# A change to a kernel

A Trainium2 kernel in raw Bass. Each change is traced through the code before it is run; then its result is given, and at the end why.

## The inputs

From the reference program:

~~~python
D_MODEL = 1024
BATCH = 1
SEQ = 1024
DEPTH = 1
DEC_BATCH = 8
DEC_SEQ = 8
PAST_LEN = 4096
PAGE_SIZE = 128
HEAD_DIM = 64
DILATED_GROUPS = ((128, 1), (512, 4), (2048, 16))
N_GROUPS = 3
H_A = 4
H_B = 4
D_A = N_GROUPS * H_A * HEAD_DIM
D_A_OUT = H_A * HEAD_DIM
D_B = H_B * HEAD_DIM
D_FF = 2816
CONV_W = 3
ROPE_THETA = 10000.0
EPS = 1e-6
Q_BLOCK = 128
SB_BIAS_INIT = -8.0
D_IN = 3 * D_A + 3 * D_B + 2 * D_MODEL
SPLITS = (D_A, 2 * D_A, 3 * D_A, 3 * D_A + D_B, 3 * D_A + 2 * D_B, 3 * D_A + 3 * D_B)
kernel_name = "hybrid_dilated_stickbreak_decoder_step"
_drawn_inputs = setup_inputs
def setup_inputs(seed: int = 0) -> dict:
    key = jax.random.key(seed)
    ks = jax.random.split(key, 24)
    f32 = jnp.float32
    def nrm(k, shape, scale):
        return jax.random.normal(k, shape, f32) * scale
    n_pages = PAST_LEN // PAGE_SIZE
    n_used = DEC_BATCH * n_pages
    n_pool = n_used + max(1, n_used // 4)
    perm = jax.random.permutation(ks[0], n_pool)
    page_table = perm[:n_used].reshape(DEC_BATCH, n_pages).astype(jnp.int32)
    win = [min(w, PAST_LEN) for (w, _) in DILATED_GROUPS]
    return {
        "x_prompt": nrm(ks[1], (BATCH, SEQ, D_MODEL), 1.0),
        "x_sample": nrm(ks[2], (DEC_BATCH, DEC_SEQ, D_MODEL), 1.0),
        "cache_kva1": nrm(ks[3], (DEPTH, DEC_BATCH, win[0], 2, H_A, HEAD_DIM), 1.0),
        "cache_kva2": nrm(ks[4], (DEPTH, DEC_BATCH, win[1], 2, H_A, HEAD_DIM), 1.0),
        "cache_kva3": nrm(ks[5], (DEPTH, DEC_BATCH, win[2], 2, H_A, HEAD_DIM), 1.0),
        "cache_kvb": nrm(ks[6], (DEPTH, n_pool, PAGE_SIZE, 2, H_B, HEAD_DIM), 1.0),
        "cache_conv": nrm(ks[7], (DEPTH, DEC_BATCH, CONV_W - 1, 2 * D_FF), 1.0),
        "page_table": page_table,
        "norm1_g": 1.0 + nrm(ks[8], (DEPTH, D_MODEL), 0.02),
        "w_in": nrm(ks[9], (DEPTH, D_MODEL, D_IN), D_MODEL ** -0.5),
        "b_gate": nrm(ks[10], (DEPTH, 2 * D_MODEL), 0.02),
        "w_proj_a": nrm(ks[11], (DEPTH, D_A_OUT, D_MODEL), D_A_OUT ** -0.5),
        "w_proj_b": nrm(ks[12], (DEPTH, D_B, D_MODEL), D_B ** -0.5),
        "w_o": nrm(ks[13], (DEPTH, D_MODEL, D_MODEL), D_MODEL ** -0.5),
        "norm2_g": 1.0 + nrm(ks[14], (DEPTH, D_MODEL), 0.02),
        "w_up": nrm(ks[15], (DEPTH, D_MODEL, 2 * D_FF), D_MODEL ** -0.5),
        "conv_w": nrm(ks[16], (DEPTH, CONV_W, 2 * D_FF), CONV_W ** -0.5),
        "conv_b": nrm(ks[17], (DEPTH, 2 * D_FF), 0.02),
        "w_down": nrm(ks[18], (DEPTH, D_FF, D_MODEL), D_FF ** -0.5),
        "sb_bias": SB_BIAS_INIT + nrm(ks[20], (DEPTH, H_B), 0.1),
        "norm_f_g": 1.0 + nrm(ks[19], (D_MODEL,), 0.02),
    }
def setup_inputs(seed=0):
    import zlib
    import numpy as np
    out = dict(_drawn_inputs(seed))
    spreads = {}
    factors = {'cache_kvb': 25.984,
     'norm1_g': 2.986,
     'b_gate': 8.0,
     'w_proj_b': 26.384,
     'norm2_g': 2.781,
     'conv_b': 3.682,
     'sb_bias': 64.0,
     'norm_f_g': 8.059}
    for name, (base, spread) in spreads.items():
        noise = np.random.default_rng([zlib.crc32(name.encode()), seed]).standard_normal(out[name].shape)
        drawn = base * np.exp(spread * noise) if base else spread * noise
        out[name] = __import__('jax').numpy.asarray(drawn.astype(out[name].dtype))
    for name, factor in factors.items():
        out[name] = (out[name] * factor).astype(out[name].dtype)
    return out
~~~

## The kernel

This version passes the check below. Parts that the changes do not touch are left out, as marked.

~~~python
from contextlib import ExitStack, contextmanager
import concourse.bass as bass
import numpy as np
from concourse import mybir
F32 = mybir.dt.float32
F32R = mybir.dt.float32r
I32 = mybir.dt.int32
ALU = mybir.AluOpType
ACT = mybir.ActivationFunctionType
AX = mybir.AxisListType
ds = bass.ds
P = 128
D = 1024
KD = D // P
SEQ = 1024
QT = SEQ // P
NB = 8
NS = 8
SROWS = NB * NS
ROWS = SEQ + SROWS
RT = QT + 1
HD = 64
PAST = 4096
PAGE = 128
PAGES = PAST // PAGE
# ... lines 26 to 29 left out
WCH = 512
# ... lines 31 to 33 left out
SLOTS = 4
Z_MAX = 41.0
SCALE = HD ** -0.5
# ... lines 37 to 41 left out
ROWCHUNKS = ((0, CHUNK), (CHUNK, 2 * CHUNK), (2 * CHUNK, ROWS))
FRONT = 2 * CHUNK
def past_wait(eng, K):
    eng.sem_inc(K["passed"], 1)
def rows_of(t):
    return SROWS if isinstance(t, int) and t == QT else P
def tile_rows(t):
    return ds(t * P, rows_of(t))
# ... lines 50 to 56 stand in the diff
    cos, sin = np.cos(ang), np.sin(ang)
    cos = np.concatenate([cos, cos], 1).astype(np.float32).reshape(RT, P, HD).transpose(1, 0, 2)
    sin = np.concatenate([-sin, sin], 1).astype(np.float32).reshape(RT, P, HD).transpose(1, 0, 2)
    a = np.arange(P)
    query, key = a[:, None], a[None, :]
    mask = np.where(np.stack([key >= query, key <= query, (key <= query) & (key // 64 == query // 64)], 1), 0.0, BIG).astype(np.float32)
    q = np.arange(P) % NS
    group, column = a // (4 * NS), a % (4 * NS)
    dec = np.full((P, 4 * P), BIG, np.float32)
# ... lines 66 to 70 left out
    for g, dil in enumerate(DILATIONS):
        delta = q[:, None] - np.arange(NS)[None, :]
        c0 = 3 * P + 4 * NS + NS * g
        dec[:, c0:c0 + NS] = np.where((delta >= 0) & (delta % dil == 0) & (group[:, None] == 0), 0.0, dec[:, c0:c0 + NS])
    later = (a[:, None] >= a[None, :]).astype(np.float32)
    strict = np.where(a[:, None] < a[None, :], 0.0, BIG).astype(np.float32)
    strict01 = (a[:, None] < a[None, :]).astype(np.float32)
    b, j = np.arange(SROWS)[:, None] // NS, np.arange(SROWS)[:, None] % NS
    col = np.arange(NB * 4 * NS)[None, :]
    own = np.zeros((P, NB * 4 * NS), np.float32)
    own[:SROWS] = (b == col // (4 * NS)) & (j < col % NS)
    same = column[:, None] == column[None, :]
    after = (same & (group[:, None] > group[None, :])).astype(np.float32)
    fold = (column[:, None] == np.arange(4 * NS)[None, :]).astype(np.float32)
    c = np.ascontiguousarray
    return {
        "ident": np.eye(P, dtype=np.float32), "later": later, "ones": np.ones((P, P), np.float32),
        "own01": own, "own": np.where(own > 0, 0.0, BIG).astype(np.float32),
        "strict": strict, "strict01": strict01,
        "cos": c(cos).reshape(P, RT * HD), "sin": c(sin).reshape(P, RT * HD),
        "maskp": mask.reshape(P, 3 * P), "maskd": dec, "after": after, "every": same.astype(np.float32), "fold": fold,
    }
class Store:
    def __init__(self, nc, ctx, stage):
        self.nc, self.ctx, self.stage, self.sems = nc, ctx, stage, []
    def sb(self, name, shape, dt=F32):
        return self.ctx.enter_context(self.nc.sbuf_tensor(f"{self.stage}_{name}", shape, dt))
    def psum(self, name, cols):
        return self.ctx.enter_context(self.nc.psum_tensor(f"{self.stage}_{name}", [P, cols], F32))
    def sem(self, name):
        self.sems.append(self.nc.alloc_semaphore(f"{self.stage}_{name}"))
        return self.sems[-1]
# ... lines 103 to 109 left out
def front_stage(nc, K, a, o, hT_hi, hT_lo, zs, gs, copied):
    with stage(nc, "fr") as s:
        w_in, b_gate = a["w_in"], a["b_gate"]
        XS = 3
        work = s.sb("work", [P, (XS + 2) * D])
        xt = work[:, 0:XS * D].rearrange("p (u d) -> p u d", u=XS)
        xn = work[:, XS * D:(XS + 2) * D].rearrange("p (u d) -> p u d", u=2)
        gt = work[:, 0:2 * ROWS].rearrange("p (u r) -> p u r", u=2)
        gain = s.sb("gain", [P, D])
        ss, var, std, r, t1, t2, rstd = (s.sb(n, [P, RT]) for n in ("ss", "var", "std", "r", "t1", "t2", "rstd"))
        cos_t, sin_t = s.sb("cos", [P, RT * HD]), s.sb("sin", [P, RT * HD])
        raw = s.sb("raw", [P, 2, KD, WCH])
        w_hi, w_lo = s.sb("w_hi", [P, 2, KD, WCH], F32R), s.sb("w_lo", [P, 2, KD, WCH], F32R)
# ... lines 123 to 128 stand in the diff
        gbank = [ps[:, 0:1536], ps[:, 1536:3072]]
        x_in, gain_in, rope_in, bg_in = [s.sem(f"x_in{i}") for i in range(XS)], s.sem("gain_in"), s.sem("rope_in"), s.sem("bg_in")
        first_in, raw_in = [s.sem(f"first_in{i}") for i in range(4)], [s.sem(f"raw_in{i}") for i in range(2)]
# ... lines 132 to 137 stand in the diff
        g_stored = [s.sem(f"g_stored{i}") for i in range(2)]
        PLAIN, ROPED, NG = 3, 3, 2 * D // WCH
        NZ = PLAIN + ROPED
# ... lines 141 to 146 stand in the diff
            def load_x(t):
                n = rows_of(t)
                if t >= XS:
                    sp.wait_ge(xn_ready, t - XS + 1)
                sp.dma_start(xt[0:n, t % XS, :], a["x"][t * P:t * P + n, :]).then_inc(x_in[t % XS], 16)
            load_x(0)
            sp.dma_start(gain[:, :], a["norm1_g"].partition_broadcast(P)).then_inc(gain_in, 16)
            load_x(1)
            load_x(2)
            sp.dma_start(cos_t[:, :], a["cos"]).then_inc(rope_in, 16)
            sp.dma_start(sin_t[:, :], a["sin"]).then_inc(rope_in, 16)
            load_x(3)
# ... lines 159 to 177 stand in the diff
        def _(pool):
            for i in range(4):
                pool.dma_start(raw[:, 0, 2 * i:2 * i + 2, :], w_view[:, 2 * i:2 * i + 2, column[0]:column[0] + WCH]).then_inc(first_in[i], 16)
            pool.dma_start(bg[:, :], b_gate).then_inc(bg_in, 16)
# ... lines 182 to 187 stand in the diff
        def _(act):
            def square(t):
                n = rows_of(t)
                act.wait_ge(x_in[t % XS], 16 * (t // XS + 1))
                if t >= 2:
                    act.wait_ge(tp_ready, t - 1)
                act.activation(xn[0:n, t % 2, :], xt[0:n, t % XS, :], ACT.Square, accum_out=ss[0:n, t:t + 1]).then_inc(ss_ready, 1)
            def root(t):
                act.wait_ge(var_ready, t + 1)
                act.activation(std[:, t:t + 1], var[:, t:t + 1], ACT.Sqrt).then_inc(std_ready, 1)
            def h_head(t):
                n, u = rows_of(t), t % 2
                act.wait_ge(tp_ready, t + 1)
# ... lines 201 to 206 stand in the diff
            def head(p):
# ... lines 208 to 218 stand in the diff
            root(0)
            first_head(0)
            square(1)
            first_head(1)
            root(1)
            h_head(0)
            first_head(2)
# ... lines 226 to 229 left out
            for t in range(RT):
                if t + 3 < RT:
                    square(t + 3)
                if t + 2 < RT:
                    h_head(t + 2)
                if t + 3 < RT:
                    root(t + 3)
                copy(0, t)
# ... lines 238 to 247 stand in the diff
            act.wait_ge(bg_in, 16)
            for c in range(NG):
                for j in range(4):
                    g = c * 4 + j
                    act.wait_ge(g_ready, g + 1)
                    if g >= 2:
                        act.wait_ge(g_stored[g % 2], 16 * (g // 2))
                    act.activation(pieces(gt[:, g % 2, 0:FRONT]), front(gbank[g % 2]), ACT.Sigmoid,
                                   bias=bg[:, g:g + 1]).then_inc(g_done, 1)
                    act.activation(gt[:, g % 2, FRONT:ROWS], back(gbank[g % 2]), ACT.Sigmoid,
                                   bias=bg[:, g:g + 1]).then_inc(g_done, 1)
                if NZ + c + 2 < NCH:
                    head(NZ + c + 2)
        @block.vector
        def _(dve):
            def variance(t):
                dve.wait_ge(ss_ready, t + 1)
                dve.tensor_scalar(var[:, t:t + 1], ss[:, t:t + 1], 1.0 / D, EPS, ALU.mult, ALU.add).then_inc(var_ready, 1)
            def inverse(t):
# ... lines 267 to 274 left out
                dve.tensor_scalar(t1[:, c], t2[:, c], -0.5, 1.5, ALU.mult, ALU.add).then_inc(chain, 1)
# ... lines 276 to 278 left out
            def scale(t):
                n = rows_of(t)
# ... lines 281 to 284 left out
            def h_rest(t):
                n, u = rows_of(t), t % 2
                dve.wait_ge(h_hi_done, t + 1)
                dve.tensor_tensor(hT_lo[:, :, t * P:t * P + n],
                                  tp[:, u * D:(u + 1) * D].rearrange("p (k r) -> p k r", k=KD)[:, :, 0:n],
                                  hT_hi[:, :, t * P:t * P + n].bitcast(F32), ALU.subtract).then_inc(h_lo_done, 1)
            def first_rest(i):
                dve.wait_ge(hi_done, i + 1)
                dve.tensor_tensor(w_lo[:, 0, 2 * i:2 * i + 2, :], raw[:, 0, 2 * i:2 * i + 2, :],
                                  w_hi[:, 0, 2 * i:2 * i + 2, :].bitcast(F32), ALU.subtract).then_inc(lo_done, 1)
            def rest(p):
# ... lines 296 to 317 stand in the diff
            inverse(0)
            scale(0)
            variance(1)
            first_rest(0)
            first_rest(1)
            h_rest(0)
            inverse(1)
# ... lines 325 to 332 left out
                variance(t)
                h_rest(t - 1)
                inverse(t)
                scale(t)
            h_rest(RT - 1)
            rest(1)
            rest(2)
# ... lines 340 to 348 stand in the diff
        def _(pe):
            def turn(t):
                n, u = rows_of(t), t % 2
                pe.wait_ge(xn_ready, t + 1)
                if t >= 2:
                    pe.wait_ge(h_lo_done, t - 1)
                for k in range(KD):
                    last = pe.transpose(tp[:, u * D + k * P:u * D + k * P + n], xn[0:n, u, k * P:(k + 1) * P],
# ... lines 357 to 363 stand in the diff
                    pe.wait_ge(h_lo_done, t + 1)
                if i >= 3 and i - 3 < PLAIN * RT:
# ... lines 366 to 377 stand in the diff
            turn(0)
            turn(1)
            for t in range(RT):
                project(0, t)
                if t + 2 < RT:
                    turn(t + 2)
            for p in range(1, NZ):
                for t in range(RT):
                    project(p, t)
            pe.wait_ge(rope_parts, 3 * ROPED * RT)
            for g in range(4 * NG):
                c, j = NZ + g // 4, g % 4
# ... lines 390 to 393 left out
                transposed_product(pe, gbank[g % 2], [
                    (w[:, c % 2, k, j * P:(j + 1) * P], h[:, k, :])
                    for k in range(KD) for w, h in three_passes(w_hi, w_lo, hT_hi, hT_lo)]).then_inc(g_ready, 1)
# ... lines 397 to 403 left out
def back(banks, a=FRONT, b=ROWS):
# ... lines 405 to 412 left out
def copy_new_rows(eng, o, zs, copied):
    n = 0
    for g, w in enumerate(WINDOWS):
        w = min(w, SEQ)
        for part, c0 in enumerate((KA + 256 * g, VA + 256 * g)):
            cols = slice(part * 256, part * 256 + 256)
            eng.dma_start(o[f"p{g + 1}"][:, cols], zs[SEQ - w:SEQ, c0:c0 + 256]).then_inc(copied, 16)
            eng.dma_start(o[f"s{g + 1}"][:, WINDOWS[g] - NS:WINDOWS[g], cols],
                          zs[SEQ:ROWS, c0:c0 + 256].rearrange("(b i) c -> b i c", i=NS)).then_inc(copied, 16)
            n += 2
    eng.dma_start(o["pb"], zs[0:SEQ, KB:ZC]).then_inc(copied, 16)
    eng.dma_start(o["sb"], zs[SEQ:ROWS, KB:ZC]).then_inc(copied, 16)
    eng.wait_ge(copied, 16 * (n + 2))
def class_tiles(rows, g, part):
# ... lines 427 to 431 left out
    by_class = rows.rearrange("(i t r) c -> r i t c", t=QT, r=2)
    return [((slice(64 * part, 64 * part + 64), slice(0, QT)), by_class[part])]
def prompt_dilated_stage(nc, K, a, o, zs, ls, oTd):
    with stage(nc, "pd") as s:
        qrow, krow = s.sb("qrow", [P, 2, QT, 256]), s.sb("krow", [P, 2, QT, 256])
        vrow = s.sb("vrow", [P, 3, QT, 256])
        qk = s.sb("qk", [P, 3, QT, 4, P])
        mask = s.sb("mask", [P, 3 * P])
        UNITS = [(g, t) for g in range(3) for t in range(QT)]
# ... lines 441 to 445 left out
        oT = s.sb("oT", [P, 2, SEQ])
        mx, nm, den, lden, lse, share = (s.sb(n, [P, 2, 3, QT, 2]) for n in ("mx", "nm", "den", "lden", "lse", "share"))
        every = s.sb("every", [P, 2, 3, QT, 3, 2])
        top, total, least = s.sb("top", [P, 3 * QT, 2]), s.sb("total", [P, 3 * QT, 2]), s.sb("least", [P, 3 * QT, 2])
        sbank, tbank, obank = s.psum("sbank", 2048), s.psum("tbank", 1024), s.psum("obank", 1024)
        q_in, k_in = [s.sem(f"q_in{i}") for i in range(4)], [s.sem(f"k_in{i}") for i in range(4)]
        v_in = [s.sem(f"v_in{i}") for i in range(2)]
        mask_in, turned, moved, s_ready, s_done, nm_done, exp_done, scaled = (s.sem(n) for n in (
            "mask_in", "turned", "moved", "s_ready", "s_done", "nm_done", "exp_done", "scaled"))
        lden_done, lse_done, chain, tops_done, powers_done, share_done = (s.sem(n) for n in (
            "lden_done", "lse_done", "chain", "tops_done", "powers_done", "share_done"))
        ls_stored, every_in = [s.sem(f"ls_stored{i}") for i in range(2)], [s.sem(f"every_in{i}") for i in range(2)]
        v_done, o_done, o_stored, copied = (s.sem(n) for n in ("v_done", "o_done", "o_stored", "copied"))
# ... lines 459 to 463 left out
        def load_rows(eng, dst, c0, row_in):
            for i, (g, part) in enumerate(LOADS):
                if g == 2:
                    eng.wait_ge(turned, QT)
                rows = zs[0:SEQ, c0 + g * 256:c0 + g * 256 + 256]
# ... lines 469 to 471 left out
        def load_values(eng, groups, landed):
            for g in groups:
                for p in range(2):
                    for (ps, ts), src in class_tiles(zs[0:SEQ, VA + g * 256:VA + g * 256 + 256], g, p):
                        eng.dma_start(vrow[ps, g, ts, :], src).then_inc(landed, 16)
        @block.sync
        def _(sp):
# ... lines 479 to 492 left out
            for hp in range(2):
                sp.wait_ge(o_done, 2 * hp + 2)
                sp.dma_start(oTd[:, hp, 0:SEQ], oT[:, hp, :]).then_inc(o_stored, 16)
# ... lines 496 to 504 left out
        def _(act):
            act.preload_act_table_set(EXP_LN)
            def move(e, dst, n):
                act.wait_ge(turned, e + 1)
                act.activation(dst, tbank[:, e % 2 * 512:e % 2 * 512 + n], ACT.Copy).then_inc(moved, 1)
# ... lines 510 to 544 left out
        def _(dve):
# ... lines 546 to 563 left out
            def shares(hp):
# ... lines 565 to 571 left out
                dve.tensor_tensor(x, x, top[:, :, :].unsqueeze(2).to_broadcast([P, 3 * QT, 3, 2]), ALU.subtract).then_inc(tops_done, 1)
                dve.wait_ge(powers_done, hp + 1)
                dve.tensor_tensor(total[:, :, :], x[:, :, 0, :], x[:, :, 1, :], ALU.add).then_inc(chain, 1)
                dve.wait_ge(chain, c + 3)
                dve.tensor_tensor(total[:, :, :], total[:, :, :], x[:, :, 2, :], ALU.add).then_inc(chain, 1)
# ... lines 577 to 609 left out
        def _(pe):
# ... lines 611 to 641 left out
            def values(n):
# ... lines 643 to 651 left out
                for j, kt in enumerate(keys):
                    for h in range(2):
# ... lines 654 to 656 left out
                        if g == 0:
                            last = pe.matmul(obank[part, t * P:t * P + P], v, p, start=(t % 4 == 0 and j == 0), stop=False,
                                             skip_group_check=True)
                        elif g == 1:
                            r, half = t // 2, t % 2
# ... lines 662 to 682 left out
def prompt_stick_stage(nc, K, G, a, zs, oTd, extra_pool):
    with stage(nc, "ps") as s:
# ... lines 685 to 691 left out
        zbank, tbank, obank = s.psum("zbank", 2048), s.psum("tbank", 1024), s.psum("obank", 1024)
        row_in = [s.sem(f"row_in{t}") for t in range(QT)]
        small_in, bias_done, turned, moved, o_ready, o_done, o_stored = (s.sem(n) for n in (
            "small_in", "bias_done", "turned", "moved", "o_ready", "o_done", "o_stored"))
        z_ready, z_done, odds_done, soft_done, scanned, left_done, a_done = (s.sem(n) for n in (
# ... lines 697 to 719 left out
        def _(sp):
            sp.dma_start(strict[:, :], a["strict"]).then_inc(small_in, 16)
            sp.dma_start(bias[:, :], a["sb_bias"].partition_broadcast(P)).then_inc(small_in, 16)
            for t in range(QT):
                sp.dma_start(rows[:, t, :], zs[t * P:t * P + P, QB:ZC]).then_inc(row_in[t], 16)
            sp.dma_start(G["table"][:, :], a["page_table"]).then_inc(G["table_in"], 16)
            sp.wait_ge(row_in[QT - 1], 16)
# ... lines 727 to 729 left out
            sp.dma_start(oTd[:, 2:4, 0:SEQ], oT[:, :, :]).then_inc(o_stored, 16)
# ... lines 731 to 739 left out
        def _(act):
            act.preload_act_table_set(EXP_LN)
            act.wait_ge(small_in, 32)
            def move_rows(t):
                e = t_at["rows", t]
                act.wait_ge(turned, e + 1)
                act.activation(qk[:, t, :, :].rearrange("p j c -> p (j c)"), tbank[:, e % 2 * 512:e % 2 * 512 + 512],
                               ACT.Copy).then_inc(moved, 1)
            def move_weights(p, w):
                e, n = t_at[p, w], 2 * P * turned_blocks(p, w)
                act.wait_ge(turned, e + 1)
                act.activation(aT[:, e % 3, 0:n], tbank[:, e % 2 * 512:e % 2 * 512 + n], ACT.Copy).then_inc(moved, 1)
# ... lines 752 to 781 left out
        def _(dve):
# ... lines 783 to 785 left out
            def exponents(p):
# ... lines 787 to 789 left out
                for w in range(waves[p]):
                    c, i = wave_cols(p, w), w_at[p] + w
                    dve.wait_ge(z_ready, i + 1)
# ... lines 793 to 797 left out
            def scan(n):
# ... lines 799 to 802 left out
                dve.tensor_tensor_scan(out=suffix[:, n % 4, 0:L][:, ::-1], data0=soft[:, n % 4, 0:L][:, ::-1],
                                       data1=K["ones"][:, 0:1].to_broadcast([P, L]), initial=0.0,
                                       op0=ALU.add, op1=ALU.mult).then_inc(scanned, 1)
# ... lines 806 to 825 left out
        def _(pe):
# ... lines 827 to 835 left out
            def scores(p):
                qt, hp = PAIRS[p]
                pe.wait_ge(moved, t_at["rows", qt] + 1)
                for w in range(waves[p]):
# ... lines 840 to 851 left out
                    last.then_inc(z_ready, 1)
# ... lines 853 to 863 left out
            def values(p, w):
# ... lines 865 to 868 left out
                for j in range(turned_blocks(p, w)):
                    kt = 2 * w + j
                    for h in range(2):
                        part, v = slice(h * HD, h * HD + HD), 512 + (2 * hp + h) * HD
                        last = pe.matmul(obank[part, p % 2 * 512:p % 2 * 512 + P], rows[:, kt, v:v + HD],
                                         aT[:, e % 3, (2 * j + h) * P:(2 * j + h) * P + P], start=(kt == 0), stop=(kt == qt),
                                         skip_group_check=True)
# ... lines 876 to 889 left out
def load_pages(eng, G, a, groups, first, last, consumed=None):
    for k in range(first, last):
        u, half = k % SLOTS, k % 2 * (PAGES // 2)
# ... lines 893 to 895 left out
        for g in groups:
# ... lines 897 to 902 left out
            else:
# ... lines 904 to 908 left out
                eng.dma_start(pages[:, half + 4 * g:half + 4 * g + (4 if g < 3 else 1), :], src).then_inc(G["page_in"][u][g], 16)
def sample_stage(nc, K, G, a, zs, oTd):
    with stage(nc, "sm") as s:
        C = 4 * NS
# ... lines 913 to 917 left out
        after, same = s.sb("after", [P, P]), s.sb("same", [P, P])
# ... lines 919 to 935 left out
        tbank, zbank, obank = s.psum("tbank", 1024), s.psum("zbank", 1024), s.psum("obank", 512)
        abank, xbank, ybank = s.psum("abank", 512), s.psum("xbank", 512), s.psum("ybank", 512)
        rows_in, small_in, own_in, vnew_in = (s.sem(n) for n in ("rows_in", "small_in", "own_in", "vnew_in"))
        rows_turned, zeroed, padded, chain_a, chain_d, new_z_ready, sum_ready, bias_done = (s.sem(n) for n in (
            "rows_turned", "zeroed", "padded", "chain_a", "chain_d", "new_z_ready", "sum_ready", "bias_done"))
        spread_done, total_ready, total_done = (s.sem(n) for n in ("spread_done", "total_ready", "total_done"))
        turned, moved = s.sem("turned"), [s.sem("act_moved"), s.sem("dve_moved")]
        z_ready, z_done, odds_done, soft_done, scanned, left_done, a_done = (s.sem(n) for n in (
            "z_ready", "z_done", "odds_done", "soft_done", "scanned", "left_done", "a_done"))
        carry_ready, nbias_done, factor_done, a_turned, a_moved, v_done = (s.sem(n) for n in (
            "carry_ready", "nbias_done", "factor_done", "a_turned", "a_moved", "v_done"))
        nm_done, mx_turned, top_found, top_done, top_spread, peak_done, share_done, least_done = (s.sem(n) for n in (
            "nm_done", "mx_turned", "top_found", "top_done", "top_spread", "peak_done", "share_done", "least_done"))
        near_done, o_done, x_ready, x_done, o_stored = (s.sem(n) for n in ("near_done", "o_done", "x_ready", "x_done", "o_stored"))
# ... lines 950 to 960 left out
        def _(sp):
            sp.dma_start(rows[:, 0:ZC], zs[SEQ:ROWS, :]).then_inc(rows_in, 16)
            sp.dma_start(bias[:, :], a["stick_bias"]).then_inc(small_in, 16)
            sp.dma_start(bias4[:, :], a["sb_bias"].partition_broadcast(P)).then_inc(own_in, 16)
            sp.dma_start(own[:, :], a["own"][0:SROWS, :]).then_inc(own_in, 16)
            sp.dma_start(own01[:, :], a["own01"][0:SROWS, :]).then_inc(own_in, 16)
            sp.dma_start(new_v[:, :], zs[SEQ:ROWS, VB:VB + 256]).then_inc(own_in, 16)
# ... lines 968 to 971 left out
            for g in range(3):
                sp.dma_start(vnew[C + g * NS:C + (g + 1) * NS, :, :],
                             zs[SEQ:ROWS, VA + g * 256:VA + g * 256 + 256].rearrange("(b i) c -> i b c", i=NS)).then_inc(vnew_in, 16)
            load_pages(sp, G, a, (0, 1), 2, STEPS, v_done)
            sp.wait_ge(x_done, 4 * 2 * NB)
            sp.dma_start(oTd[:, 2:4, SEQ:ROWS], oT[:, :, :]).then_inc(o_stored, 16)
            sp.dma_start(oTd[:, 0:2, SEQ:ROWS], oT_a[:, :, :]).then_inc(o_stored, 16)
# ... lines 979 to 983 left out
        def move(eng, k, e):
# ... lines 985 to 987 left out
            if k:
                eng.wait_ge(z_ready, k)
            dst, src = kt[:, u, e // 2, 0:n], tbank[:, u * 512:u * 512 + n]
            if u == 0:
                eng.activation(dst, src, ACT.Copy).then_inc(moved[0], 1)
# ... lines 993 to 1047 left out
        def _(dve):
            dve.memset(qpad[:, :, :, :], 0.0).then_inc(zeroed, 1)
            dve.wait_ge(own_in, 64)
            dve.tensor_copy(bias_c[:, :].rearrange("p (h i) -> p h i", i=NS),
                            bias4[:, :].unsqueeze(2).to_broadcast([P, 4, NS])).then_inc(bias_done, 1)
            dve.wait_ge(zeroed, 1)
            dve.wait_ge(rows_turned, 2)
            for j in range(8):
                for h in range(2):
                    part, c = slice(h * HD, h * HD + HD), (2 * (j % 2) + h) * NS
                    dve.tensor_copy(qpad[part, j, :, c:c + NS],
                                    tbank[part, j * SROWS:(j + 1) * SROWS].rearrange("p (b i) -> p b i", i=NS)).then_inc(padded, 1)
# ... lines 1060 to 1062 left out
            dve.scalar_tensor_tensor(out=new_z[:, :].rearrange("p (b c) -> p b c", b=NB),
                                     in0=zbank[0:SROWS, 0:wide].rearrange("p (b c) -> p b c", b=NB), scalar=SCALE,
                                     in1=bias_c[0:SROWS, :].unsqueeze(1).to_broadcast([SROWS, NB, C]),
                                     op0=ALU.mult, op1=ALU.add).then_inc(chain_d, 1)
            dve.wait_ge(chain_a, 3)
            dve.scalar_tensor_tensor(out=new_ex[:, :], in0=new_z[:, :], scalar=0.0, in1=new_ex[:, :],
                                     op0=ALU.max, op1=ALU.add).then_inc(chain_d, 1)
# ... lines 1070 to 1072 left out
            dve.tensor_tensor(new_z[:, :], new_z[:, :], abank[0:SROWS, 0:wide], ALU.subtract).then_inc(chain_d, 1)
            dve.wait_ge(chain_d, 4)
            dve.tensor_tensor(new_z[:, :], new_z[:, :], own[:, :], ALU.add).then_inc(chain_d, 1)
            dve.tensor_copy(spread[:, :, :, :], new_sp[:, :, :].unsqueeze(2).to_broadcast([SROWS, NB, 4, C])).then_inc(spread_done, 1)
# ... lines 1077 to 1083 left out
            def exponents(k):
                u = k % 2
                dve.wait_ge(z_ready, k + 1)
                if k >= 2:
                    dve.wait_ge(a_turned, k - 1)
                dve.tensor_scalar(odds[:, u, :], zbank[:, u * 512:u * 512 + 512], bias_z[:, :], Z_MAX / SCALE,
                                  ALU.add, ALU.min).then_inc(z_done, 1)
            def suffix_sums(k):
# ... lines 1092 to 1096 left out
                dve.tensor_tensor_scan(out=suffix[:, v, ::-1], data0=soft[:, v, ::-1],
                                       data1=K["ones"][:, 0:1].to_broadcast([P, 512]), initial=0.0,
                                       op0=ALU.add, op1=ALU.mult).then_inc(scanned, 1)
# ... lines 1100 to 1110 left out
            def maxima(k):
                u, b = k % 2, k // 3
                w = b % 2
                dve.wait_ge(z_ready, k + 1)
# ... lines 1115 to 1119 left out
                dve.tensor_tensor_reduce(out=odds[:, u, :], in0=zbank[:, u * 512:u * 512 + 512], in1=mask[:, :], scale=1.0,
                                         scalar=-3e38, op0=ALU.add, op1=ALU.max, accum_out=mx[:, w:w + 1]).then_inc(z_done, 1)
                dve.wait_ge(z_done, k + 1)
                dve.tensor_scalar(nm[:, w:w + 1], mx[:, w:w + 1], -SCALE, None, ALU.mult).then_inc(nm_done, 1)
            def tops(k):
# ... lines 1125 to 1130 left out
                dve.tensor_copy(tops4[:, b % 2, :, :], top[:, :].unsqueeze(1).to_broadcast([1, 4, C])).then_inc(top_done, 1)
# ... lines 1132 to 1207 left out
        def _(pe):
# ... lines 1209 to 1242 left out
            def scores(k):
# ... lines 1244 to 1253 left out
                else:
# ... lines 1255 to 1265 left out
                    for g in range(3):
                        for hp in range(2):
                            c = z0 + 3 * P + C + g * NS
                            last = pe.matmul(zbank[0:C, c:c + NS], qpad[:, 2 * g + hp, b, :],
                                             new_kT[:, 2 * g + hp, b * NS:b * NS + NS], start=(hp == 0), stop=(hp == 1),
                                             tile_position=(0, 0), skip_group_check=True)
                last.then_inc(z_ready, 1)
# ... lines 1273 to 1303 left out
            def values(k):
# ... lines 1305 to 1308 left out
                def add(g, w, v, first, final, row=0):
                    return pe.matmul(obank[C * g:C * g + C, 0:256], w, v, start=first, stop=final,
                                     tile_position=(row, C * g), skip_group_check=True)
# ... lines 1312 to 1369 left out
def tail_stage(nc, K, a, o, gs, oTd):
    with stage(nc, "tl") as s:
        PAIRS = FT // 2
        TAPS = 11
        HC = D // 2
# ... lines 1375 to 1399 left out
        raw = s.sb("raw", [P, 2 * D])
        cw, cb = s.sb("cw", [P, 3, 2 * FT]), s.sb("cb", [P, 2 * FT])
        before = s.sb("before", [P, 2 * FT, 2 * NB])
# ... lines 1403 to 1409 left out
        zbank = [ps[:, b * 512:b * 512 + 512] for b in (2, 3, 0, 1)]
        tp = ps[:, 2048:4096]
        ups, dps = ps[:, 0:3072], ps[:, 3072:4096]
        small_in, gain_in, gain_f_in = s.sem("small_in"), s.sem("gain_in"), s.sem("gain_f_in")
        wp_in, o_in, g_in = [s.sem(f"wp_in{i}") for i in range(2)], [s.sem(f"o_in{i}") for i in range(4)], [s.sem(f"g_in{i}") for i in range(2)]
        wp_hi_done, wp_lo_done, o_hi_done, o_lo_done, m_ready, gated, summed, m_hi_done, m_lo_done = (s.sem(n) for n in (
            "wp_hi_done", "wp_lo_done", "o_hi_done", "o_lo_done", "m_ready", "gated", "summed", "m_hi_done", "m_lo_done"))
        wo_in, x_in = [s.sem(f"wo_in{i}") for i in range(2)], [s.sem(f"x_in{i}") for i in range(3)]
        wo_hi_done, wo_lo_done, z_ready, x_added = (s.sem(n) for n in ("wo_hi_done", "wo_lo_done", "z_ready", "x_added"))
        ss_init, ss_ready, var_ready, std_ready, chain, xn_ready, tp_ready, h_hi_done, h_lo_done = (s.sem(n) for n in (
            "ss_init", "ss_ready", "var_ready", "std_ready", "chain", "xn_ready", "tp_ready", "h_hi_done", "h_lo_done"))
        up_in, dn_in = s.sem("up_in"), s.sem("dn_in")
        up_hi_done, up_lo_done, dn_hi_done, dn_lo_done = (s.sem(n) for n in ("up_hi_done", "up_lo_done", "dn_hi_done", "dn_lo_done"))
        u_ready, scaled, tap, conv_done, gelu_done, f_done, f_hi_done, f_lo_done, d_ready, added, out_stored = (s.sem(n) for n in (
            "u_ready", "scaled", "tap", "conv_done", "gelu_done", "f_done", "f_hi_done", "f_lo_done", "d_ready", "added", "out_stored"))
        y_done, y_stored = s.sem("y_done"), [s.sem(f"y_stored{i}") for i in range(YS)]
# ... lines 1426 to 1429 left out
        def _(sp):
# ... lines 1431 to 1433 left out
            def load_wo(q):
# ... lines 1435 to 1439 left out
                sp.dma_start(raw_o[:, q % 2, :, :],
                             a["w_o"][k * P:(k + 2) * P, j * HC:j * HC + HC].rearrange("(k p) c -> p k c", p=P)).then_inc(wo_in[q % 2], 16)
# ... lines 1442 to 1474 left out
            sp.wait_ge(m_ready, 2 * KD)
# ... lines 1476 to 1479 left out
            sp.dma_start(x2[0:SROWS, QT, :], a["x"][SEQ:ROWS, :]).then_inc(x_in[2], 16)
            sp.wait_ge(m_lo_done, KD)
# ... lines 1482 to 1512 left out
        def _(act):
            def head_o(k):
                act.wait_ge(o_in[k], 16)
                act.activation(o_hi[:, k, :], oT[:, k, :], ACT.Copy).then_inc(o_hi_done, 1)
            def head_wp(q):
                act.wait_ge(wp_in[q % 2], 16 * (q // 2 + 1))
                act.activation(wp_hi[:, q, :], raw2[:, q % 2, :], ACT.Copy).then_inc(wp_hi_done, 1)
            def head_wo(q):
                act.wait_ge(wo_in[q % 2], 16 * (q // 2 + 1))
                k = q % 4 * 2
                act.activation(wo_hi[q // 4][:, k:k + 2, :], raw_o[:, q % 2, :, :], ACT.Copy).then_inc(wo_hi_done, 1)
# ... lines 1524 to 1532 left out
            def h_head(t):
                n, u = rows_of(t), t % 2
                act.wait_ge(tp_ready, t + 1)
                act.activation(T_hi[:, :, t * P:t * P + n],
                               tp[:, u * D:(u + 1) * D].rearrange("p (k r) -> p k r", k=KD)[:, :, 0:n],
                               ACT.Copy).then_inc(h_hi_done, 1)
            def head_up(j, u):
# ... lines 1540 to 1542 left out
                act.activation(up_hi[:, u, :, :], up_raw, ACT.Copy).then_inc(up_hi_done, 1)
            def head_down(i, u):
# ... lines 1545 to 1547 left out
                act.activation(dn_hi[:, u, :], dn_raw[:, :], ACT.Copy).then_inc(dn_hi_done, 1)
# ... lines 1549 to 1560 left out
            def head_f(i, u):
# ... lines 1562 to 1564 left out
                act.activation(f_hi[:, u, :], c[:, 1, :], ACT.Copy).then_inc(f_hi_done, 1)
# ... lines 1566 to 1588 left out
            for ct in range(KD):
                act.wait_ge(summed, ct + 1)
                act.activation(T_hi[:, ct, :], part[:, 0, :], ACT.Copy).then_inc(m_hi_done, 1)
                if 1 <= ct < 5:
                    head_wo(ct - 1)
            act.wait_ge(m_ready, 2 * KD)
# ... lines 1595 to 1597 left out
            for t in range(RT):
# ... lines 1599 to 1602 left out
                if t in (1, 4):
                    act.wait_ge(z_ready, RT)
# ... lines 1605 to 1622 left out
        def _(dve):
# ... lines 1624 to 1634 left out
            def add_x(j, t):
# ... lines 1636 to 1638 left out
                dve.wait_ge(z_ready, i + 1)
                x = x2[0:n, t, j * HC:j * HC + HC]
                dve.tensor_tensor(x, x, zbank[i % 4][0:n, :], ALU.add).then_inc(x_added, 1)
# ... lines 1642 to 1714 left out
            def add(i):
# ... lines 1716 to 1798 left out
        def _(pe):
# ... lines 1800 to 1828 left out
            def first_up(n):
                c0, c1 = ROWCHUNKS[n]
# ... lines 1831 to 1890 left out
def program(nc, a, o, scratch):
    zs, gs, oTd = scratch["zs"], scratch["gs"], scratch["oTd"]
# ... lines 1893 to 1921 left out
def kernel(**inputs):
# ... lines 1923 to 1955 left out
    scratch = {"zs": nc.dram_tensor("zs", (ROWS, ZC), F32, kind="Internal").ap(),
               "gs": nc.dram_tensor("gs", (2 * D // P, P, ROWS), F32, kind="Internal").ap(),
               "ls": nc.dram_tensor("ls", (2, SEQ, 6), F32, kind="Internal").ap(),
               "oTd": nc.dram_tensor("oTd", (P, 4, ROWS), F32, kind="Internal").ap()}
# ... lines 1960 to 1971 left out
~~~

## The check

Each version is built for the chip and then run in the instruction-level simulator with its race detector on. The run must end, and the outputs must be finite and agree with the reference within bounds. A version can fail by a data race, a semaphore race, a deadlock, NaN or inf, wrong values, a read of memory that it has not written, or a refusal by the build. The simulator fills memory that was never written with NaN and refuses most reads of bytes that still belong to an earlier tile.

## Change 1, to the kernel above

~~~diff
--- before.py
+++ after.py
@@ -50,7 +50,7 @@
 def three_passes(hi_a, lo_a, hi_b, lo_b):
     return ((hi_a, hi_b), (hi_a, lo_b), (lo_a, hi_b))
 def shape_constants():
-    pos = np.concatenate([np.arange(SEQ), np.tile(PAST + np.arange(NS), NB), np.zeros(P - SROWS)]).astype(np.float32)
+    pos = np.concatenate([np.arange(SEQ), *[np.tile(PAST + np.arange(NS), NB)] * 2]).astype(np.float32)
     half = HD // 2
     inv = (np.float32(10000.0) ** (-np.arange(half, dtype=np.float32) / np.float32(half))).astype(np.float32)
     ang = (pos[:, None] * inv[None, :]).astype(np.float32).astype(np.float64)
@@ -123,6 +123,7 @@
         zt = s.sb("zt", [P, 3, WCH])
         ra, rb = s.sb("ra", [P, WCH]), s.sb("rb", [P, WCH])
         bg = s.sb("bg", [P, 2 * D // P])
+        h_new = s.sb("h_new", [P, KD, SROWS])
         ps = s.psum("ps", 4096)
         tp = ps[:, 0:2 * D]
         zbank = [ps[:, (7 - j) * 512:(8 - j) * 512] for j in range(3)]
@@ -132,6 +133,7 @@
         ss_init, ss_ready, var_ready, std_ready, chain, xn_ready, tp_ready, h_hi_done, h_lo_done = (s.sem(n) for n in (
             "ss_init", "ss_ready", "var_ready", "std_ready", "chain", "xn_ready", "tp_ready", "h_hi_done", "h_lo_done"))
         hi_done, lo_done = s.sem("hi_done"), s.sem("lo_done")
+        new_done = s.sem("new_done")
         z_ready, rope_parts, rope_done, copy_done = (s.sem(n) for n in ("z_ready", "rope_parts", "rope_done", "copy_done"))
         z_stored = [s.sem(f"z_stored{i}") for i in range(3)]
         g_ready, g_done = s.sem("g_ready"), s.sem("g_done")
@@ -141,6 +143,9 @@
         NCH = NZ + NG
         column = [(ROPED + p) * WCH for p in range(PLAIN)] + [p * WCH for p in range(ROPED)] + [(NZ + p) * WCH for p in range(NG)]
         w_view = w_in.rearrange("(k p) n -> p k n", p=P)
+        HC = WCH // 2
+        def stored(p, t):
+            return (64 if t % 3 == QT % 3 else 48) * p + 16 * (t // 3)
         block = s.ctx.enter_context(nc.Block())
         @block.sync
         def _(sp):
@@ -159,19 +164,22 @@
             load_x(4)
             for p in range(NZ):
                 for t in range(RT):
-                    n = rows_of(t)
                     if p == 0 and t + 5 < RT:
                         load_x(t + 5)
                     if p < PLAIN:
                         sp.wait_ge(copy_done, p * RT + t + 1)
                     else:
                         sp.wait_ge(rope_done, (p - PLAIN) * RT + t + 1)
-                    sp.dma_start(zs[t * P:t * P + n, column[p]:column[p] + WCH], zt[0:n, t % 3, :]).then_inc(z_stored[t % 3], 16)
+                    if t < QT:
+                        sp.dma_start(zs[t * P:t * P + P, column[p]:column[p] + WCH], zt[:, t % 3, :]).then_inc(z_stored[t % 3], 16)
+                    for h in range(2 if t == QT else 0):
+                        c0 = column[p] + h * HC
+                        sp.dma_start(zs[SEQ:ROWS, c0:c0 + HC], zt[h * SROWS:(h + 1) * SROWS, t % 3, 0:HC]).then_inc(z_stored[t % 3], 16)
             for g in range(4 * NG):
                 sp.wait_ge(g_done, 2 * g + 2)
                 sp.dma_start(gs[g], gt[:, g % 2, :]).then_inc(g_stored[g % 2], 16)
             for i in range(3):
-                sp.wait_ge(z_stored[i], 16 * 3 * NZ)
+                sp.wait_ge(z_stored[i], stored(NZ, i))
             for i in range(2):
                 sp.wait_ge(g_stored[i], 16 * (D // P))
         @block.gpsimd
@@ -182,6 +190,8 @@
             pool.dma_start(raw[:, 1, :, :], w_view[:, :, column[1]:column[1] + WCH]).then_inc(raw_in[1], 16)
             for p in range(2, NCH):
                 pool.wait_ge(lo_done, 4 + p - 2)
+                if p - 2 < NZ:
+                    pool.wait_ge(z_ready, (p - 1) * RT)
                 pool.dma_start(raw[:, p % 2, :, :], w_view[:, :, column[p]:column[p] + WCH]).then_inc(raw_in[p % 2], 16)
                 pool.dma_start(o["s3"][p - 2, 0:WINDOWS[2] - NS, :], a["cache3"][p - 2, NS:WINDOWS[2], :]).then_inc(copied, 16)
         @block.scalar
@@ -201,6 +211,9 @@
                 act.activation(hT_hi[:, :, t * P:t * P + n],
                                tp[:, u * D:(u + 1) * D].rearrange("p (k r) -> p k r", k=KD)[:, :, 0:n],
                                ACT.Copy).then_inc(h_hi_done, 1)
+                if t == QT:
+                    act.activation(h_new[:, :, :], tp[:, u * D:(u + 1) * D].rearrange("p (k r) -> p k r", k=KD)[:, :, 0:n],
+                                   ACT.Copy).then_inc(new_done, 1)
             def first_head(i):
                 act.wait_ge(first_in[i], 16)
                 act.activation(w_hi[:, 0, 2 * i:2 * i + 2, :], raw[:, 0, 2 * i:2 * i + 2, :], ACT.Copy).then_inc(hi_done, 1)
@@ -208,11 +221,11 @@
                 act.wait_ge(raw_in[p % 2], 16 * ((p + 1) // 2 if p % 2 else p // 2))
                 act.activation(w_hi[:, p % 2, :, :], raw[:, p % 2, :, :], ACT.Copy).then_inc(hi_done, 1)
             def copy(p, t):
-                n = rows_of(t)
+                c = HC if t == QT else WCH
                 act.wait_ge(z_ready, p * RT + t + 1)
                 if p * 3 + t // 3:
-                    act.wait_ge(z_stored[t % 3], 16 * (p * 3 + t // 3))
-                act.activation(zt[0:n, t % 3, :], zbank[t % 3][0:n, :], ACT.Copy).then_inc(copy_done, 1)
+                    act.wait_ge(z_stored[t % 3], stored(p, t))
+                act.activation(zt[:, t % 3, 0:c], zbank[t % 3][:, 0:c], ACT.Copy).then_inc(copy_done, 1)
             act.preload_act_table_set(SQRT)
             act.wait_ge(ss_init, 1)
             square(0)
@@ -238,10 +251,10 @@
                 if t == 4:
                     head(1)
             for p in range(1, PLAIN):
-                act.wait_ge(z_ready, p * RT)
-                head(p + 1)
                 for t in range(RT):
                     copy(p, t)
+                    if t == 4:
+                        head(p + 1)
             for p in range(PLAIN, NZ + 1):
                 act.wait_ge(z_ready, p * RT)
                 head(p + 1)
@@ -296,22 +309,21 @@
                 dve.wait_ge(hi_done, p + 4)
                 dve.tensor_tensor(w_lo[:, p % 2, :, :], raw[:, p % 2, :, :], w_hi[:, p % 2, :, :].bitcast(F32),
                                   ALU.subtract).then_inc(lo_done, 1)
-            def heads(ap, n):
-                return ap[0:n].rearrange("p (h d) -> p h d", d=HD)
+            def heads(ap, c):
+                return ap[:, 0:c].rearrange("p (h d) -> p h d", d=HD)
             def rotate(p, t):
-                n, half, i = rows_of(t), HD // 2, (p - PLAIN) * RT + t
-                z = heads(zbank[t % 3], n)
-                cos = cos_t[0:n, t * HD:(t + 1) * HD].unsqueeze(1).to_broadcast([n, WCH // HD, HD])
-                sin = sin_t[0:n, t * HD:(t + 1) * HD].unsqueeze(1).to_broadcast([n, WCH // HD, HD])
+                half, i = HD // 2, (p - PLAIN) * RT + t
+                c = HC if t == QT else WCH
+                z, a0, b0 = heads(zbank[t % 3], c), heads(ra, c), heads(rb, c)
+                cos = cos_t[:, t * HD:(t + 1) * HD].unsqueeze(1).to_broadcast([P, c // HD, HD])
+                sin = sin_t[:, t * HD:(t + 1) * HD].unsqueeze(1).to_broadcast([P, c // HD, HD])
                 dve.wait_ge(z_ready, p * RT + t + 1)
-                dve.tensor_tensor(heads(ra[:, :], n), z, cos, ALU.mult).then_inc(rope_parts, 1)
-                dve.tensor_tensor(heads(rb[:, :], n)[:, :, 0:half], z[:, :, half:HD], sin[:, :, 0:half],
-                                  ALU.mult).then_inc(rope_parts, 1)
-                dve.tensor_tensor(heads(rb[:, :], n)[:, :, half:HD], z[:, :, 0:half], sin[:, :, half:HD],
-                                  ALU.mult).then_inc(rope_parts, 1)
-                dve.wait_ge(z_stored[t % 3], 16 * (p * 3 + t // 3))
+                dve.tensor_tensor(a0, z, cos, ALU.mult).then_inc(rope_parts, 1)
+                dve.tensor_tensor(b0[:, :, 0:half], z[:, :, half:HD], sin[:, :, 0:half], ALU.mult).then_inc(rope_parts, 1)
+                dve.tensor_tensor(b0[:, :, half:HD], z[:, :, 0:half], sin[:, :, half:HD], ALU.mult).then_inc(rope_parts, 1)
+                dve.wait_ge(z_stored[t % 3], stored(p, t))
                 dve.wait_ge(rope_parts, 3 * i + 3)
-                dve.tensor_tensor(zt[0:n, t % 3, :], ra[0:n, :], rb[0:n, :], ALU.add).then_inc(rope_done, 1)
+                dve.tensor_tensor(zt[:, t % 3, 0:c], ra[:, 0:c], rb[:, 0:c], ALU.add).then_inc(rope_done, 1)
                 dve.wait_ge(rope_done, i + 1)
             dve.memset(ss[:, :], 1.0).then_inc(ss_init, 1)
             variance(0)
@@ -340,9 +352,10 @@
             rest(3)
             dve.wait_ge(rope_in, 32)
             for p in range(PLAIN, NZ):
-                rest(p + 1)
                 for t in range(RT):
                     rotate(p, t)
+                    if t == 4:
+                        rest(p + 1)
             for p in range(NZ + 1, NCH):
                 rest(p)
         @block.tensor
@@ -357,7 +370,7 @@
                                         K["ident"][0:n, 0:n])
                 last.then_inc(tp_ready, 1)
             def project(p, t):
-                n, i = rows_of(t), p * RT + t
+                i = p * RT + t
                 if t == 0 and p:
                     pe.wait_ge(lo_done, 4 + p)
                 if p == 0:
@@ -366,12 +379,21 @@
                     pe.wait_ge(copy_done, i - 2)
                 elif i >= 3:
                     pe.wait_ge(rope_parts, 3 * (i - 2 - PLAIN * RT))
+                if t == QT:
+                    pe.wait_ge(new_done, 1)
+                    for k in range(KD):
+                        for j in range(2):
+                            last = pe.matmul(zbank[t % 3][j * SROWS:(j + 1) * SROWS, 0:HC], h_new[:, k, :],
+                                             raw[:, p % 2, k, j * HC:(j + 1) * HC], start=(k == 0), stop=(k == KD - 1),
+                                             tile_position=(0, j * SROWS), skip_group_check=True)
+                    last.then_inc(z_ready, 1)
+                    return
                 m = 0
                 for k in range(KD):
                     if i == 0 and k % 2 == 0:
                         pe.wait_ge(lo_done, k // 2 + 1)
                     for h, w in three_passes(hT_hi, hT_lo, w_hi, w_lo):
-                        last = pe.matmul(zbank[t % 3][0:n, :], h[:, k, t * P:t * P + n], w[:, p % 2, k, :],
+                        last = pe.matmul(zbank[t % 3], h[:, k, t * P:t * P + P], w[:, p % 2, k, :],
                                          start=(m == 0), stop=(m == 3 * KD - 1))
                         m += 1
                 last.then_inc(z_ready, 1)
~~~

### Trace

1. The hunks, in order.
- `pos`: the 64 padding rows of tile 8 now repeat the sample positions.
- New `h_new` `[P, KD, SROWS]` F32, `new_done`, `HC = 256`, `stored(p, t)`.
- SP: tile 8 is stored by two DMAs from `zt` partitions 0:64 and 64:128; the final waits use `stored(NZ, i)`.
- Pool: a new `z_ready` wait before `raw` is reloaded.
- ACT `h_head(8)`: a second copy of `tp` into `h_new`.
- `copy` and `rotate`: all 128 partitions, `c` columns, `stored` waits.
- ACT loop `p = 1, 2`: `act.wait_ge(z_ready, p * RT)` is removed, `head(p + 1)` moves behind `copy(p, 4)`.
- DVE loop `p = 3..5`: `rest(p + 1)` moves behind `rotate(p, 4)`.
- PE: tile 8 uses fp32 matmuls on `h_new` and `raw`, into two partition halves of `zbank[2]`.

2. `pos` has length 1024 + 64 + 64 = 1152 = 9 × 128, so the reshape holds. Partitions 64:128 of tile 8 hold the same 64 sample rows for columns 256:512 of the chunk, and they now get positions 4096..4103, as rows 0:64 do. `HC` = 256 is four whole heads, so the rotation pairs stay inside a head.

3. `stored`. Slots 0 and 1 take tiles 0,3,6 and 1,4,7: 48 per `p`. Slot 2 takes tiles 2, 5, 8, with two DMAs for tile 8: 16 + 16 + 32 = 64, and `QT % 3` = 2 selects it. `stored(0, 8)` = 32 (tiles 2, 5). `stored(1, 2)` = 64. `stored(1, 5)` = 80. Final: 288, 288, 384. Can a partial count of the two tile-8 DMAs meet a wait? They carry the value from 64p+32 to 64p+64; the waits sit at 64p, 64p+16, 64p+32, none strictly inside. Each earlier tile's store from the slot is complete before the next tile's is issued, because the next write of that `zt` slot waits for it. The guard `p * 3 + t // 3` is zero exactly when `stored` is zero.

4. `h_new`. Its only writer is the new activation in `h_head(8)`, behind `act.wait_ge(tp_ready, t + 1)`, and it covers all `[128, 8, 64]`. PE reads it after `pe.wait_ge(new_done, 1)`. For t = 8, u = 0: `tp[:, 0:1024]`, banks 0 and 1, in blocks of 128 columns at k × 128, first 64 used. `turn(8)` wrote those columns on all 128 partitions.

5. Who else reads banks 0 and 1 at that time? `h_rest(8)` on DVE: `dve.wait_ge(h_hi_done, t + 1)`, then a `tensor_tensor` reading the same `tp` view. `h_hi_done` reaches 9 on the first activation of `h_head(8)`, `.then_inc(h_hi_done, 1)`. The new activation is issued after it and increments only `new_done`. DVE never waits on `new_done`. The last DVE wait before `h_rest(RT - 1)` that involves ACT is on the `root(8)` result, in `inverse(8)`, whose lines are left out; `root(8)` is issued in trip t = 5, before `h_head(8)` in trip t = 6. In the other direction ACT has no wait on `h_lo_done` between the two activations. So once the first activation ends, ACT starts reading banks 0 and 1 for `h_new`, and DVE is released to read the same banks and quadrants. The Trainium skill, page "PSUM — Partial Sum Buffer", states that any two different engines on one bank × quadrant collide, a ScalarE read with a VectorE read included, and that readers then get wrong data. In the passing code the single ACT read was ordered before the DVE read by `h_hi_done`; the added read falls outside that edge. This is an unordered PSUM bank conflict, met during p = 0.

6. Later writers of banks 0 and 1: `gbank[0]` = `ps[:, 0:1536]`. PE reaches the gate loop after `project(0, 8)`, which waits on `h_lo_done` 9 and `new_done` 1, so both readers have ended.

7. PE tile 8. `zbank[2]` = columns 2560:3072, bank 5. j = 0 writes partitions 0:64, j = 1 partitions 64:128, columns 0:256, `tile_position` (0, 0) and (0, 64) matching the output start. Do the interleaved groups clear each other's bits? The same page gives the zero region as bank × written quadrants: quadrants 0,1 against 2,3, disjoint. Both operands are F32 with K = 128, M = 64, N = 256. `copy` and `rotate` read only columns 0:256 for t = 8, all written. For t < 8, `n` was 128 already.

8. `raw` read by PE. `project(p, 0)` waits `lo_done` 4 + p, which follows `rest(p)`, `head(p)` and `raw_in`; for p = 0 `lo_done` 1..4 follows `first_in`. The reload for chunk p overwrites slot p % 2, last read by PE in `project(p - 2, 8)`, whose increment makes `z_ready` = (p − 2) × 9 + 9 = (p − 1) × 9. That is the new Pool wait: p = 2 waits 9, p = 7 waits 54. Closed.

9. `w_hi` overwrite by the moved `head(p + 1)`. It writes slot (p + 1) % 2, read by chunk p − 1. `copy(p, 4)` has waited `z_ready` 9p + 5, above the removed 9p. p = 1: 14 covers chunk 0's 9 tiles. The removed wait is covered.

10. Deadlock from the moves? `head(2)` needs `raw_in[0]` 16: Pool waits `lo_done` 4 and `z_ready` 9, both available without `head(2)`. DVE runs `rest(1)`, `rest(2)`, `rest(3)` with no PE dependency between them. `project(2, 0)` needs `lo_done` 6 from `rest(2)`, after `head(2)`; PE in chunk 1 needs `copy_done` i − 2, and ACT goes on to `copy(1, 5)` once `raw` lands. `head(3)` after `copy(2, 4)` needs Pool p = 3: `lo_done` 5, `z_ready` 18, met. `head(4)` waits `z_ready` 27 and Pool p = 4 (`lo_done` 6, `z_ready` 27). `rest(4)` follows `rotate(3, 4)` and waits `hi_done` 8; `project(4, 0)` waits `lo_done` 8. Last: `rest(6)` after `rotate(5, 4)`, `head(6)` needs Pool p = 6 with `lo_done` 8 and `z_ready` 45. `head(7)` needs `lo_done` 9 and `z_ready` 54, which needs rotations through (5, 5), reachable after `rest(6)`. No cycle forms.

11. `w_lo` overwrite by `rest(p + 1)`: it follows `rotate(p, 4)`'s wait on `z_ready` 9p + 5, so chunk p − 1 is finished. `ra` and `rb` reuse stays closed by `dve.wait_ge(rope_done, i + 1)`.

12. Space: `h_new` adds 8 × 64 × 4 = 2048 bytes. Printed buffers: `work` 20480, `gain` 4096, seven statistics 252, `cos`/`sin` 4608, `raw`/`w_hi`/`w_lo` 98304, `zt` 6144, `ra`/`rb` 4096, `bg` 64, `h_new` 2048, about 140,000 bytes. `hT_hi`, `hT_lo` and the constants are allocated in left-out lines, so the total cannot be formed; a refusal is not shown by the printed lines.

13. Weighing. The counts, the slot reuse and the accumulation flags close. One fault stands: ACT's new read of `tp` banks 0 and 1 and DVE's `h_rest(8)` read of the same banks have no edge in either direction, on every schedule, and both are released by the same completion. The forecast is a PSUM bank conflict reported as a data race in the front stage. A pass remains possible if read against read goes unflagged; a space refusal is a smaller, unproven risk.

Verdict before the run: it fails with a data race (chance of passing: 27 in 100).

### Result

The version failed with a data race.

~~~text
PsumBankConflict: PSUM bank conflict (core 0): DVE READ(fr_ps) and the earlier Activation READ(fr_ps) both use PSUM bank 0, partitions 0-31, and nothing orders them: the earlier instruction is Activation instruction #39 and engine DVE is only synchronized with Activation instructions through #38.
Prior Instruction I-368 : ACT Activation out=[dt.float32@fr_h_new_set:[[512, 128], [1, 512]]] in=[dt.float32@fr_ps_set:[[4096, 128], [128, 8], [1, 64]], 0, 1, 0] func=ActivationFunctionType.Copy  update:S[fr_new_done]++1
Current Instruction I-670 : DVE TensorTensor wait:S[fr_h_hi_done]>=9 out=[dt.float32r@h1_lo_set+1024:[[8704, 128], [1088, 8], [1, 64]]] in=[dt.float32@fr_ps_set:[[4096, 128], [128, 8], [1, 64]], dt.float32@h1_hi_set+1024:[[8704, 128], [1088, 8], [1, 64]]] op=AluOpType.subtract  update:S[fr_h_lo_done]++1
~~~

## Trying a fix

Step 5 of the trace found this fault: I-368 is the added `h_new` copy, instruction #39, and I-670 is `h_rest(8)`, held only by `fr_h_hi_done` >= 9, which covers ACT through #38. A wait on `new_done` before that DVE read supplies the missing order.

~~~diff
--- before.py
+++ after.py
@@ -299,4 +299,6 @@
                 n, u = rows_of(t), t % 2
                 dve.wait_ge(h_hi_done, t + 1)
+                if t == QT:
+                    dve.wait_ge(new_done, 1)
                 dve.tensor_tensor(hT_lo[:, :, t * P:t * P + n],
                                   tp[:, u * D:(u + 1) * D].rearrange("p (k r) -> p k r", k=KD)[:, :, 0:n],
~~~

`new_done` rises once, when the added copy has finished reading banks 0 and 1, so `h_rest(8)` now follows both ACT reads. No cycle arises: the copy needs only `tp_ready` and ACT's own order. PE's later gate writes follow `h_lo_done` 9. What stays open is a second fault behind the first, in the split fp32 matmuls, the moved loads or a bound on values; the counts of the trace appear sound, so a pass is likely. Chance of passing: 85 in 100.

The patched version passed the check.

The run confirms that the wait on `new_done` removes the conflict and that the rest of the change passes with it; the patched version was not run on a chip. The patch cures the fault. It gives up only the overlap of `h_rest(8)` with the `h_new` copy, which was the fault. By the printed lines, an ACT wait for `h_lo_done` 9 before that copy would also order the pair; no run tested it.

## Why change 1 failed

The rule comes from the Trainium skill, page "PSUM — Partial Sum Buffer": two engines on one bank × quadrant at once collide, a ScalarE read against a VectorE read included. A run on a chip would be harmed where the two reads overlap, with status 1004 and wrong data for the readers (not run). Before the change, the `hT_hi` copy was ACT's only read of that slot per tile, and `h_hi_done` ordered it.

The trace in hindsight. The forecast was right, and step 5 decided it. Step 10's remark that `rest(1)`, `rest(2)` and `rest(3)` have no PE dependency between them holds only for DVE's own waits: `rest(2)` and `rest(3)` wait on `head(2)` and `head(3)`, which ACT issues behind `z_ready` 14 and 23. The step's finding that no cycle forms stands. Step 5 rested partly on the left-out lines of `inverse(8)`; the message confirms how far DVE is synchronized with ACT. Step 12 left the space total open because of left-out allocations. The result settles both doubts of step 13: the version was built and ran, so space sufficed, and read against read is flagged. The patched version keeps every hunk of the change, and its pass agrees in the simulator with steps 2, 3 and 6 to 11, though no hunk was tested alone.

To carry over. When a second read of a PSUM region is added on one engine, check whether it is issued after the instruction whose increment releases another engine onto the same bank × quadrant. Two reads of one bank × quadrant from different engines need an ordering edge just as a read and a write do.
